# A change to a kernel

A Trainium2 kernel in Tile. Each change is traced through the code before it is run; then its result is given, and at the end why.

## The inputs

From the reference program:

~~~python
D_MODEL = 1024
BATCH = 1
SEQ = 1024
DEPTH = 2
N_A_LAYERS = DEPTH // 2
N_B_LAYERS = DEPTH - N_A_LAYERS
CONV_WIDTH = 31
FOX_HEADS = 16
FOX_HEAD_DIM = D_MODEL // FOX_HEADS
MEM_LEN = 256
MEM_HEADS = 4
MEM_HEAD_DIM = D_MODEL // MEM_HEADS
D_FF = 4 * D_MODEL
Q_BLOCK = 128
RMS_EPS = 1e-6
LN_EPS = 1e-5
kernel_name = "yoco_conformer_fox_hybrid"
_drawn_inputs = setup_inputs
def setup_inputs(seed: int = 0) -> dict:
    key = jax.random.key(seed)
    ks = iter(jax.random.split(key, 40))
    def nrm(shape, scale):
        return jax.random.normal(next(ks), shape, jnp.float32) * scale
    def gain(shape):
        return 1.0 + nrm(shape, 0.05)
    D = D_MODEL
    return {
        "x": nrm((BATCH, SEQ, D), 1.0),
        "mem": nrm((BATCH, MEM_LEN, D), 1.0),
        "norm_mix_g": gain((DEPTH, D)),
        "norm_mem_g": gain((DEPTH, D)),
        "norm_memsrc_g": gain((DEPTH, D)),
        "norm_ff_g": gain((DEPTH, D)),
        "mem_wq": nrm((DEPTH, D, D), D ** -0.5),
        "mem_wk": nrm((DEPTH, D, D), D ** -0.5),
        "mem_wv": nrm((DEPTH, D, D), D ** -0.5),
        "mem_wo": nrm((DEPTH, D, D), 0.5 * D ** -0.5),
        "ff_w1": nrm((DEPTH, D, D_FF), D ** -0.5),
        "ff_w2": nrm((DEPTH, D_FF, D), 0.5 * D_FF ** -0.5),
        "conv_pw1_w": nrm((N_A_LAYERS, D, 2 * D), D ** -0.5),
        "conv_pw1_b": nrm((N_A_LAYERS, 2 * D), 0.02),
        "conv_dw_w": nrm((N_A_LAYERS, CONV_WIDTH, D), CONV_WIDTH ** -0.5),
        "conv_dw_b": nrm((N_A_LAYERS, D), 0.02),
        "conv_ln_g": gain((N_A_LAYERS, D)),
        "conv_ln_b": nrm((N_A_LAYERS, D), 0.02),
        "conv_pw2_w": nrm((N_A_LAYERS, D, D), 0.5 * D ** -0.5),
        "conv_pw2_b": nrm((N_A_LAYERS, D), 0.02),
        "kv_norm_g": gain((D,)),
        "kvf_w": nrm((D, 2 * D + FOX_HEADS), D ** -0.5),
        "fgate_b": 3.0 + nrm((FOX_HEADS,), 0.5),
        "fox_wq": nrm((N_B_LAYERS, D, D), D ** -0.5),
        "fox_wo": nrm((N_B_LAYERS, D, D), 0.5 * D ** -0.5),
        "final_norm_g": gain((D,)),
    }
def setup_inputs(seed=0):
    import zlib
    import numpy as np
    out = dict(_drawn_inputs(seed))
    spreads = {}
    factors = {'norm_mix_g': 3.057,
     'norm_mem_g': 8.0,
     'norm_memsrc_g': 8.0,
     'conv_pw1_b': 7.631,
     'conv_dw_b': 4.435,
     'conv_ln_g': 3.036,
     'conv_ln_b': 8.0,
     'kv_norm_g': 6.351}
    for name, (base, spread) in spreads.items():
        noise = np.random.default_rng([zlib.crc32(name.encode()), seed]).standard_normal(out[name].shape)
        drawn = base * np.exp(spread * noise) if base else spread * noise
        out[name] = __import__('jax').numpy.asarray(drawn.astype(out[name].dtype))
    for name, factor in factors.items():
        out[name] = (out[name] * factor).astype(out[name].dtype)
    return out
~~~

## The kernel

This version passes the check below. Parts that the changes do not touch are left out, as marked.

~~~python
import math
from contextlib import ExitStack, contextmanager
from functools import partial
from collections import defaultdict, deque
from itertools import chain
import concourse.bass as bass
import concourse.tile as tile
from concourse import mybir
from concourse._compat import with_exitstack
from concourse.masks import make_causal_mask, make_identity
F32 = mybir.dt.float32
F32R = mybir.dt.float32r
AF = mybir.ActivationFunctionType
ALU = mybir.AluOpType
AX = mybir.AxisListType
PSUM = bass.MemoryType.PSUM
P = 128
D = 1024
S = 1024
NCH = D // P
HALF = 512
MEM = 256
MEM_HEADS = 4
FF = 4096
FFC = 1024
HEADS = 16
HD = 64
TAPS = 31
PAD = TAPS - 1
SMALL_FIRST = 4000
PROJECT_STEPS = 3
DELAYS = (3, 1)
HALVES = (slice(0, HALF), slice(HALF, S))
SEVEN = ("a11", "a12", "s2", "s1", "s3", "s4", "a22")
SEVEN_TURN = ("a11", "a12", "s2", "s3", "s1", "a22", "s4")
SEVEN_LAST = ("a11", "a12", "s2", "s1", "s4", "s3", "a22")
ENDING_FIRST = ("a11", "a12", "s2", "s1")
WEIGHT = {"a11": "b11", "a12": "b21", "s2": "t2", "s3": "t3", "s1": "t1", "a22": "t4", "s4": "b22"}
SUM = {"a11": 0, "a12": 0, "s2": 1, "s3": 1, "a22": 1, "s1": 2, "s4": 2}
SPLIT_FIRST = ("a11", "a12")
AHEAD = 4
ROWS = ((slice(0, HD), slice(HD, P)), (slice(HD, P), slice(0, HD)))
RMS_EPS = 1e-6
LN_EPS = 1e-5
COLS = {}
# ... lines 46 to 53 left out
NCOLS = _n
class Halves:
    def __init__(self, pool):
        self.tiles = [
            [pool.tile([P, HALF], F32, name=f"x{c}{t}") for t in range(2)] for c in range(NCH)
        ]
    def __getitem__(self, index):
        _, c, sl = index
        t = sl.start // HALF
        return self.tiles[c][t][:, sl.start - t * HALF : sl.stop - t * HALF]
@with_exitstack
def trunk(ctx, tc, a, out):
    nc = tc.nc
    act, dve, pool, pe = nc.scalar, nc.vector, nc.gpsimd, nc.tensor
    const = ctx.enter_context(tc.tile_pool(name="const", bufs=1))
    wp = ctx.enter_context(tc.tile_pool(name="w", bufs=2))
    dram = ctx.enter_context(tc.tile_pool(name="dram", bufs=1, space=bass.MemoryType.DRAM))
    par = const.tile([P, NCOLS], F32, name="par")
    nc.sync.dma_start(par, a["par"])
    ident = const.tile([P, P], F32, name="ident")
    make_identity(nc, ident)
    mean_col = const.tile([P, 1], F32, name="mean_col")
    dve.memset(mean_col, 1.0 / D)
    mhalf = const.tile([P, 8], F32, name="mhalf")
    dve.memset(mhalf, -0.5)
    def col(name, i):
        return par[:, COLS[name] + i : COLS[name] + i + 1]
    @contextmanager
    def in_order(engines=None):
        traced = nc.cur_bb.bb.instructions
        last = traced[-1]
        yield
        start = next(k for k in reversed(range(len(traced))) if traced[k] is last) + 1
        before = {}
        for i in traced[start:]:
            if engines and i.engine not in engines:
                continue
            if i.engine in before:
                tc.add_manual_dep(
# ... lines 93 to 98 left out
    def open_x():
        xp = xpool.enter_context(tc.tile_pool(name="x", bufs=1, side="right", reuse_waits="tile"))
        return Halves(xp)
    def load_x(x, src, sl):
        for c in range(NCH):
            nc.sync.dma_start(x[:, c, sl], src[:, c, sl])
    X = open_x()
    nrm = ctx.enter_context(tc.tile_pool(name="nrm", bufs=2))
    opool = ctx.enter_context(tc.tile_pool(name="ops", bufs=8))
    ps = ctx.enter_context(tc.tile_pool(name="ps", bufs=2, space=PSUM))
    def bank(p):
        return p.tile([P, HALF], F32, name="mm", tag="mm")
    def banks(n):
        return tc.tile_pool(name="pm", bufs=n, space=PSUM, reuse_waits="tile")
    def low(lo, src, hi):
        dve.tensor_tensor(lo, src, hi.bitcast(F32), op=ALU.subtract)
    def split(hi, lo, src):
        act.copy(hi, src)
        low(lo, src, hi)
    def token_mean(*accs):
        nb = accs[0].shape[-1] // P
        t = bank(ps)
        means = [t[:, i * nb : (i + 1) * nb] for i in range(len(accs))]
        for m, acc in zip(means, accs):
            for b in range(nb):
                pe.matmul(m[:, b : b + 1], acc[:, b * P : (b + 1) * P], mean_col, start=True, stop=True)
        return means
    def spread(v):
        nb = v.shape[-1]
        r = bank(ps)
        with tc.high_priority(offset=SMALL_FIRST):
            for b in range(nb):
                pe.matmul(
                    r[:, b * P : (b + 1) * P], v[:, b : b + 1].to_broadcast([P, P]), ident,
                    start=True, stop=True,
                )
        return r[:, : nb * P]
    def sum_of_squares(chunks):
        n = chunks[0].shape[-1]
        acc = nrm.tile([P, HALF], F32, name="acc", tag="t", bufs=4)[:, :n]
        for c, ch in enumerate(chunks):
            if c == 0:
                act.activation(acc, ch, AF.Square)
            else:
                sq = nrm.tile([P, HALF], F32, name="t", tag="t", bufs=4)[:, :n]
                act.activation(sq, ch, AF.Square)
                dve.tensor_tensor(acc, acc, sq, op=ALU.add)
        return acc
    def add_squares(acc, ch):
        sq = nrm.tile([P, HALF], F32, name="sq", tag="t", bufs=4)
        act.activation(sq, ch, AF.Square)
        if acc is None:
            return sq
        dve.tensor_tensor(acc, acc, sq, op=ALU.add)
        return acc
    def inverse_rms(chunks, eps):
        acc = sum_of_squares(chunks)
        with tc.high_priority(offset=SMALL_FIRST):
            return rms_of_sums([acc], eps)
    def rms_of_sums(accs, eps, name="r"):
        m, *rest = token_mean(*accs)
        nb = m.shape[-1]
        v = nrm.tile([P, 4], F32, name="v")[:, :nb]
        dve.tensor_scalar(v, m, eps, None, op0=ALU.add)
        for x in rest:
            dve.tensor_tensor(v, x, v, op=ALU.add)
        r = nrm.tile([P, 4], F32, name=name)[:, :nb]
        pool.tensor_tensor(r, v, mhalf[:, :nb], op=ALU.pow)
        return r
    def rmsnorm_split(tiles, chunks, gain=None, rb=None):
# ... lines 169 to 172 left out
        for c, ch in enumerate(chunks):
            t = nrm.tile([P, HALF], F32, name="h", tag="t", bufs=4)[:, :n]
# ... lines 175 to 184 left out
    def operand_tile(p):
        return p.tile([P, 2, 2, HALF], F32R, name="op", tag="op")
    def operands():
        return [
            [t[:, i].rearrange("p h n -> p (h n)") for i in range(2)]
            for t in (operand_tile(opool) for _ in range(NCH))
        ]
    def normalize(hs, gain, sl, rb=None):
        rmsnorm_split(
            [[y[:, sl] for y in h] for h in hs], [X[:, c, sl] for c in range(NCH)], gain, rb
        )
    def weights(src, gain=None):
        return loaded(raw_weights(src), gain)
    def raw_weights(src):
        raw = wp.tile([P, NCH, P], F32, name="raw", tag="raw", bufs=2)[:, :, : src.shape[-1]]
        nc.sync.dma_start(raw, src)
        return raw
    def loaded(raw, gain=None):
        n = raw.shape[-1]
        if gain:
            g = par[:, COLS[gain] : COLS[gain] + NCH].unsqueeze(2).to_broadcast([P, NCH, n])
            dve.tensor_tensor(raw, raw, g, op=ALU.mult)
        wh = wp.tile([P, NCH, P], F32R, name="wh", tag="wh")[:, :, :n]
        wl = wp.tile([P, NCH, P], F32R, name="wl", tag="wl")[:, :, :n]
        split(wh, wl, raw)
        return wh, wl
    def passes(a, b):
        return ((a[0], b[0]),) if len(a) == 1 else ((a[1], b[0]), (a[0], b[1]), (a[0], b[0]))
    def product(out_ps, terms):
        terms = [p for t in terms for p in passes(*t)]
        for i, (x, y) in enumerate(terms):
            pe.matmul(out_ps, x, y, start=i == 0, stop=i == len(terms) - 1)
    def by_weights(w, hs, sl):
        return [
            ([x[:, k, :] for x in w], [x[:, sl] for x in hs[k]]) for k in range(len(hs))
        ]
    def linear(pm, get, n, hs, evac, sls=HALVES):
        for m in range(n):
            w = get(m)
            for sl in sls:
                t = bank(pm)
                product(t, by_weights(w, hs, sl))
                evac(m, sl, t)
    def linear_by_halves(pm, get, n, hs, evac):
        for sl in HALVES:
            linear(pm, get, n, hs, evac, (sl,))
    def add_to_x(m, sl, t):
        dve.tensor_tensor(X[:, m, sl], t, X[:, m, sl], op=ALU.add)
    def conv_layer(pm, prep):
        with tc.tile_pool(name="conv", bufs=2) as cp:
# ... lines 235 to 237 left out
            def padded():
                u = cp.tile([P, 2, (PAD + S) // 2], F32, name="u")
                pool.memset(u[:, :, : PAD // 2], 0.0)
                return u
            pairs = tap_sums(cp)
            def layer_norm(s, acc):
                nm = nrm.tile([P, 4], F32, name="nm")
# ... lines 245 to 247 left out
                C = [X[:, m, HALVES[s]] for m in range(NCH)]
# ... lines 249 to 255 left out
            def add_x(m, sl, t):
                x = nrm.tile([P, HALF], F32, name="x", tag="t", bufs=4)
                nc.sync.dma_start(x, a["xT"][:, m, sl])
                dve.scalar_tensor_tensor(
                    X[:, m, sl], t, col("pw2_b", m), x, op0=ALU.add, op1=ALU.add
                )
            def gate_weights(m):
                return [weights(a["pw1"][2 * m + j]) for j in (1, 0)]
# ... lines 264 to 270 left out
            acc = [cp.tile([P, HALF], F32, name=f"acc{s}", bufs=1) for s in range(2)]
# ... lines 272 to 291 left out
            def get(m):
                if m in (3, 5):
                    split_ahead(*(("wk", "kv"), ("fox_wq", "mix1"))[m // 4])
                return weights(a["pw2"][m])
            linear(pm, get, NCH, ss, add_x)
    fox_first = {}
    def split_ahead(name, gain):
        parts = fox_first[name] = [dram.tile([P, NCH, P], F32, name=f"{name}{x}") for x in "hl"]
        for d, w in zip(parts, weights(a[name][0], gain)):
            nc.sync.dma_start(d, w.bitcast(F32))
    def gated_unit(pm, cp, m, ws, hs, u, sl):
        sg = cp.tile([P, HALF], F32, name="sg")
# ... lines 304 to 314 left out
    def tap_sums(cp):
        n = TAPS // 2
        w = par[:, COLS["dw_w"] : COLS["dw_w"] + NCH * TAPS].rearrange("p (m t) -> p m t", m=NCH)
        sums = cp.tile([P, NCH, n + 1], F32, name="sums", bufs=1)
        dve.tensor_copy(sums[:, :, n : n + 1], w[:, :, 2 * n :])
        two = w[:, :, : 2 * n].rearrange("p m (t s) -> p m t s", s=2)
        dve.tensor_tensor(sums[:, :, :n], two[:, :, :, 0], two[:, :, :, 1], op=ALU.add)
        return sums
    def convolve(cp, m, u, sums):
        n, k = S // 2, TAPS // 2
        even, odd = u[:, 0, :], u[:, 1, :]
        d0 = cp.tile([P, n + k], F32, name="d0")
        d1 = cp.tile([P, n + k - 1], F32, name="d1")
        dve.tensor_tensor(d0, even[:, : n + k], odd[:, : n + k], op=ALU.subtract)
        dve.tensor_tensor(d1, even[:, 1 : n + k], odd[:, : n + k - 1], op=ALU.subtract)
        both = cp.tile([P, n], F32, name="both")
# ... lines 331 to 346 left out
    mats = [
        (
            dram.tile([P, NCH, D], F32, name=f"mqk{layer}"),
            dram.tile([NCH, P, NCH, P], F32, name=f"mvo{layer}"),
# ... lines 351 to 355 left out
    def prep_pools(n):
        with tc.tile_pool(name="prep", bufs=2) as pp, tc.tile_pool(name="pps", bufs=n, space=PSUM) as pq:
            yield pp, pq
    def memory_matrices(pp, pq, layer):
        wq, wk, wv, wo = (a[f"mem_{n}{layer}"] for n in ("wq", "wk", "wv", "wo"))
        ad, vd = mats[layer]
        def get(src):
            raw = pp.tile([P, NCH, P], F32, name="praw", bufs=3)
            nc.sync.dma_start(raw, src)
            return raw
        mem = pp.tile([P, NCH, MEM], F32, name="mem", bufs=1)
        nc.sync.dma_start(mem, a["memT"])
        if layer == 0:
            r = inverse_rms([mem[:, c, :] for c in range(NCH)], RMS_EPS)
            rt = const.tile([P, MEM // P], F32, name="mem_r")
            rs = const.tile([P, MEM], F32, name="mem_rs")
# ... lines 372 to 374 left out
        for h in range(MEM_HEADS):
            kv = []
            for w, n in ((wk, "kt"), (wv, "vt")):
# ... lines 378 to 381 left out
                o = pp.tile([P, 2, MEM], F32, name=n, bufs=1)
# ... lines 383 to 394 left out
            for j in range(2):
                x = get(wq[h, j])
                for g in range(2):
                    t = bank(pq).rearrange("p (f m) -> p f m", f=2)
                    o = pp.tile([P, 4, P], F32, name="o").rearrange("p (f b) n -> p f (b n)", f=2)
# ... lines 400 to 409 left out
            for j in range(2):
                x = get(wo[h, j])
                for mc in range(2):
# ... lines 413 to 420 left out
                    o = pp.tile([P, 4, P], F32, name="o")
# ... lines 422 to 429 left out
    def mem_attention(layer):
        ad, vd = mats[layer]
        with (
            banks(4) as pm,
            tc.tile_pool(name="mps", bufs=2, space=PSUM, reuse_waits="tile") as pq,
            tc.tile_pool(name="mp", bufs=1) as pp,
            tc.tile_pool(name="mt", bufs=2) as tp,
        ):
            A = operands()
            for c in range(NCH):
                raw = wp.tile([P, NCH, P], F32, name="raw", tag="raw", bufs=2)
                nc.sync.dma_start(raw.rearrange("p k n -> p (k n)"), ad[:, c, :])
                split(*A[c], raw.rearrange("p k n -> p (k n)"))
            def scores(xs, sc, blk):
                scale = sc[:, blk : blk + 1]
                for g in range(2):
# ... lines 446 to 453 left out
                    p = tp.tile([P, HALF], F32, name="p", bufs=3)
                    mx = tp.tile([P, 2], F32, name="mx")
                    dve.reduce_max(mx, s.rearrange("p (h m) -> p h m", h=2), axis=AX.X)
                    nb = tp.tile([P, 2], F32, name="nb")
                    dve.tensor_scalar(nb, mx, scale, -1.0, op0=ALU.mult, op1=ALU.mult)
                    rs = tp.tile([P, 2], F32, name="rs")
# ... lines 460 to 469 left out
            def transposed(pt, blk, g, p):
                t = bank(pq)
                for i in range(4):
                    pe.transpose(t[:, i * P : (i + 1) * P], p[:, i * P : (i + 1) * P], ident)
                split(
                    *(x[:, 4 * g : 4 * g + 4, blk * P : (blk + 1) * P] for x in pt),
                    t.rearrange("p (k q) -> p k q", k=4),
                )
# ... lines 478 to 480 left out
            for sl in HALVES:
                scs.append(tp.tile([P, 16], F32, name="sc")[:, :4])
                r = inverse_rms([X[:, c, sl] for c in range(NCH)], RMS_EPS)
                dve.tensor_scalar(scs[-1], r, 1.0 / math.sqrt(D // MEM_HEADS), None, op0=ALU.mult)
            for sl, sc in zip(HALVES, scs):
                sums = None
                pt = [pp.tile([P, NCH, HALF], F32R, name=f"pt{x}") for x in "hl"]
                probs = [[x[:, k, :] for x in pt] for k in range(NCH)]
                xs = [[pp.tile([P, HALF], F32R, name=f"xs{x}{c}") for x in "hl"] for c in range(NCH)]
# ... lines 490 to 502 left out
                for m in range(NCH):
                    w, t = early[m] if m < len(early) else (weights(vd[m]), bank(pq))
                    rest = slice(half if m < len(early) else 0, HALF)
                    product(t[:, rest], by_weights(w, probs, rest))
                    add_to_x(m, sl, t)
# ... lines 508 to 512 left out
    def mlp(layer, firsts_r, seconds, copy=None, ending=None):
        w1, w2 = a[f"ff_w1{layer}"], a[f"ff_w2{layer}"]
        xs = dram.tile([P, NCH, S], F32, name=f"xs{layer}")
        UP = FF // 256
        ud = {
            x: dram.tile([P, 2, UP, HALF] if x in SPLIT_FIRST else [P, UP, HALF], F32, name=f"u{x}{layer}")
# ... lines 519 to 522 left out
        urgent, before, after = defaultdict(list), defaultdict(list), defaultdict(list)
        tags = ("wh", "wl", "raw")
        with (
            tc.tile_pool(name="more", bufs=6, reuse_waits="tile") as more,
            tc.tile_pool(name="mw", bufs=2, reuse_waits="tile") as pw,
            banks(6) as pm,
        ):
            def operand(x):
                ts = [operand_tile(opool if x in ENDING_FIRST else more) for _ in range(2)]
                return [(t[:, 0, i, :], t[:, 1, i, :]) for t in ts for i in range(2)], ts
            raw_tiles = [
                [pw.tile([P, NCH, P], F32, name=f"r{i}{j}", bufs=1) for j in range(2)] for i in range(2)
            ]
            def load_raw(g, j):
                if g < UP:
                    src = w1[g // 4 * 8 + g % 4 + 4 * j]
                else:
                    src = w2[(g - UP) // 4, g % 4 + 4 * j]
                r = raw_tiles[g % 2][j]
                nc.sync.dma_start(r, src)
                for i in range(2):
                    raws[g, f"b{i + 1}{j + 1}"] = r[:, 4 * i : 4 * i + 4, :]
            def combine(g, name):
                x, y = {"t1": ("b12", "b11"), "t2": ("b22", "t1"), "t3": ("b22", "b12"), "t4": ("b21", "t2")}[name]
                t = raws[g, "b12"] if name == "t3" else pw.tile([P, 4, P], F32, name="t", bufs=5)
                (dve if g in (2, 3, UP, UP + 1) else pool).tensor_tensor(t, raws[g, x], raws[g, y], op=ALU.subtract)
                raws[g, name] = t
            def fetch_high(n):
                w = wp.tile([P, NCH, P], F32R, name="w", tag=tags[len(highs) % 3], bufs=2)
                highs[n] = w[:, :4, :], w[:, 4:, :]
                act.copy(highs[n][0], raws[steps[n][:2]])
            def fetch_low(n):
                hi, lo = fetched[n] = highs[n]
                low(lo, raws[steps[n][:2]], hi)
            steps, again = [], {}
            for g in (1, 0):
                steps += [
                    (g, b, x, (g, c), pm)
                    for b, x, c in (("b11", "a11", "c11"), ("b21", "a12", "c11"), ("b12", "a11", "c12"), ("b22", "a12", "c12"))
                ]
            seconds_of = (("b11", "a21", "c21"), ("b12", "a21", "c22"), ("b21", "a22", "c21"), ("b22", "a22", "c22"))
            for b, x, c in seconds_of:
                again[len(steps)] = {"b11": 4, "b21": 5, "b12": 6, "b22": 7}[b]
                steps.append((0, b, x, (0, c), pm))
            for b, x, c in (seconds_of[k] for k in (0, 2, 1, 3)):
                steps.append((1, b, x, (1, c), ps))
            base = {}
            for g in range(2, 2 * UP, 2):
                base[g] = len(steps)
                for x in {UP - 2: SEVEN_TURN, UP: SEVEN, 2 * UP - 2: SEVEN_LAST}.get(g, SEVEN):
                    steps += [(g + i, WEIGHT[x], x, (g + i, SUM[x]), pm) for i in range(2)]
            end = base[2 * UP - 2] + 14
            fetches = [n for n in range(len(steps)) if n not in again]
            last_of = {s[3]: n for n, s in enumerate(steps)}
            def at(n, f, *args):
                before[n].append(partial(f, *args))
            def at_once(n, f, *args):
                urgent[n].append(partial(f, *args))
            def at_end(n, f, *args):
                after[n].append(partial(f, *args))
            def store_x(t):
                for c in range(NCH):
                    nc.sync.dma_start(xs[:, c, HALVES[t]], X[:, c, HALVES[t]])
            def normalized(c, t, rb, names):
                for k, x in zip((c, c + 4), names):
                    v = X[:, k, HALVES[t]]
                    dve.scalar_tensor_tensor(v, v, col(f"ff{layer}", k), rb, op0=ALU.mult, op1=ALU.mult)
                    act.copy(acts[x][c][0], v)
            def lows(c, t, names):
                for k, x in zip((c, c + 4), names):
                    hi, lo = acts[x][c]
                    low(lo, X[:, k, HALVES[t]], hi)
            second = {}
            def sum_second(c):
                (a11, y), (a12, z) = ([X[:, k, sl] for sl in HALVES] for k in (c, c + 4))
                for out, x1, op_, x2 in (
                    (z, y, ALU.add, z), (y, a11, ALU.subtract, y), (a11, z, ALU.subtract, a11), (a12, a12, ALU.subtract, a11),
                ):
                    dve.tensor_tensor(out, x1, x2, op=op_)
            def chunk_second(c):
                if c < 4:
                    normalized(c, 1, second["rb"], ("a21", "a22"))
                if c:
                    lows(c - 1, 1, ("a21", "a22"))
            def place(x, c):
                k, t = {"s1": (c + 4, 1), "s3": (c, 1), "s2": (c, 0), "s4": (c + 4, 0)}[x]
                return X.tiles[k][t]
            def highs_of_sums(c, names):
                for x in names:
                    act.copy(acts[x][c][0], place(x, c))
            def lows_of_sums(c, names):
                for x in names:
                    hi, lo = acts[x][c]
                    low(lo, place(x, c), hi)
                    free.append(place(x, c))
            def mean_second():
                second["r"] = rms_of_sums([seconds], RMS_EPS)
            def spread_second():
                second["rb"] = spread(second["r"])
            def open_operand(x):
                acts[x] = operand(x)[0]
            at_end(0, mean_second)
            at_end(1, spread_second)
            at(1, store_x, 1)
            for c in range(5):
                at(2 + c, chunk_second, c)
            for c in range(4):
                at(7 + 2 * c, sum_second, c)
                at(8 + 2 * c, highs_of_sums, c, ("s2", "s3"))
                at(9 + 2 * c, lows_of_sums, c, ("s2", "s3"))
                at(15 + c // 2, highs_of_sums, c, ("s1",))
                at(16 + c // 2, lows_of_sums, c, ("s1",))
            at(16, open_operand, "s4")
            for c in range(4):
                at(17 + c // 2, highs_of_sums, c, ("s4",))
                at(18 + c // 2, lows_of_sums, c, ("s4",))
            at(4, load_raw, 2, 0)
            at(5, load_raw, 2, 1)
            at(10, load_raw, 3, 0)
            at(12, load_raw, 3, 1)
            for g, b in base.items():
                late = g == UP
                if g > 2:
                    for i in range(2):
                        at(b - 13, load_raw, g + i, 0)
                        at(b - 6 + i + 2 * late, load_raw, g + i, 1)
                for i in range(2):
                    for t in ("t1", "t2"):
                        at(b - 2 + 2 * i if late else b - 1 if g + i == 3 else b - 4, combine, g + i, t)
                    at(b + i if late or g == 2 else b - 1, combine, g + i, "t3")
                at(b, combine, g, "t4")
                at(b + 1, combine, g + 1, "t4")
            uses = {}
            def tile_of(g, x):
                u[g, x] = free.popleft()
                uses[g, x] = 2 if x in SPLIT_FIRST else 1
                return u[g, x]
            def used(g, x):
                uses[g, x] -= 1
                if not uses[g, x]:
                    free.append(u.pop((g, x)))
            def squared_relu(v, src=None):
                act.activation(v, v if src is None else src, AF.Relu)
                act.activation(v, v, AF.Square)
            def rows(n):
                g, _, x, key, _ = steps[n]
                t = sums[key]
                m = u.get((g, "a21"))
                if x == "a11":
                    act.copy(tile_of(g, "a21"), t)
                elif x == "a12":
                    act.activation(tile_of(g, "a11"), t, AF.Relu)
                else:
                    q = {"s2": "a12", "s4": "a12", "s3": "a22", "s1": "a22", "a22": "a21"}[x]
                    v = u.get((g, q))
                    if v is None:
                        dve.tensor_tensor(tile_of(g, q), t, m, op=ALU.add)
                    else:
                        dve.tensor_tensor(v, t, v, op=ALU.add)
            def squares(n):
                g, _, x, key, _ = steps[n]
                order = [s[2] for s in steps[base[g - g % 2] : base[g - g % 2] + 14 : 2]]
                if x == "a12":
                    act.activation(u[g, "a11"], u[g, "a11"], AF.Square)
                elif x in ("s4", "a22", max(("s1", "s3"), key=order.index)):
                    squared_relu(u[g, {"s4": "a12", "a22": "a21"}.get(x, "a22")])
            def store(g, x):
                nc.sync.dma_start(ud[x][:, g, :], u[g, x])
                used(g, x)
            parts, hi_tiles = {}, {}
            TURN = ((UP - 2, "a12"), (UP - 1, "a12"))
            def high_inner(g, x):
                if (g, x) in TURN:
                    hi_tiles[g, x] = free.popleft()
                    hi = hi_tiles[g, x].bitcast(F32R)
                else:
                    hi = nrm.tile([P, HALF], F32R, name="uh", tag="t", bufs=4)
                parts[g, x] = hi, nrm.tile([P, HALF], F32R, name="ul", tag="t", bufs=4)
                act.copy(parts[g, x][0], u[g, x])
            def low_inner(g, x):
                hi, lo = parts.pop((g, x))
                low(lo, u[g, x], hi)
                for i, y in enumerate((hi, lo)):
                    nc.sync.dma_start(ud[x][:, i, g, :], y.bitcast(F32))
                if (g, x) in TURN:
                    free.append(hi_tiles.pop((g, x)))
                used(g, x)
            def split_inner_at(n, g, x):
                at(n, high_inner, g, x)
                at(n + 1, low_inner, g, x)
            def inner_sums(g, names, eng):
                for x in names:
                    x1, op_, x2 = {
                        "s1": ("a21", ALU.add, "a22"), "s2": ("s1", ALU.subtract, "a11"),
                        "s3": ("a11", ALU.subtract, "a21"), "s4": ("a12", ALU.subtract, "s2"),
                    }[x]
                    y1, y2 = u[g, x1], u[g, x2]
                    if x == "s3":
                        u[g, x], uses[g, x] = u.pop((g, "a21")), 1
                    else:
                        tile_of(g, x)
                    eng.tensor_tensor(u[g, x], y1, y2, op=op_)
                if "s4" in names:
                    for x in SPLIT_FIRST:
                        used(g, x)
            def store_rest(g):
                for x in ("a22", "s1", "s2", "s3", "s4"):
                    store(g, x)
            def first_outputs(g, names, square):
                for c in names:
                    x = "a" + c[1:]
                    if square:
                        act.activation(u[g, x], u[g, x], AF.Square)
                    else:
                        act.activation(tile_of(g, x), sums[g, c], AF.Relu)
            NEW = ("s1", "s2", "s3", "s4")
            at_end(15, first_outputs, 1, ("c11", "c12"), False)
            at(17, first_outputs, 1, ("c21", "c22"), False)
            at(18, first_outputs, 0, ("c11", "c12"), False)
            at(18, first_outputs, 1, ("c11", "c12", "c21", "c22"), True)
            at(19, first_outputs, 0, ("c21", "c22"), False)
            at(20, first_outputs, 0, ("c11", "c12", "c21", "c22"), True)
            for g, n in ((1, 20), (0, 23)):
                at(n, inner_sums, g, NEW, pool)
                at(n + 2, store_rest, g)
            for n, g, x in (
                (20, 1, "a11"), (21, 1, "a12"), (22, 0, "a11"), (23, 0, "a12"), (24, 2, "a11"), (25, 3, "a11"),
            ):
                split_inner_at(n, g, x)
            for g, b in base.items():
                if g >= UP:
                    continue
                last = g + 2 == UP
                for i in range(2):
                    for n in range(b + i, b + 14, 2):
                        at_once(n + 1, rows, n)
                        at_end(n + 1, squares, n)
                    if g > 2:
                        split_inner_at(b + 5 + i, g + i, "a11")
                    split_inner_at(b + (14 if last else 13) + i, g + i, "a12")
                    if not last:
                        at(b + 15 + i, inner_sums, g + i, NEW, pool)
                        at(b + 17 + 2 * i, store_rest, g + i)
                    else:
                        at(b + 13 + i, inner_sums, g + i, NEW[:2], dve)
                        at(b + 15 + i, inner_sums, g + i, NEW[2:], dve)
                        at(b + 16 + i, store_rest, g + i)
            back = {}
            def load_back(c, t):
                back[c, t] = nrm.tile([P, HALF], F32, name="x", tag="t", bufs=4)
                nc.sync.dma_start(back[c, t], xs[:, c, HALVES[t]])
            def add_back(c, t):
                v = X[:, c, HALVES[t]]
                pool.tensor_tensor(v, v, back[c, t], op=ALU.add)
            inner = {}
            def load_inner(f, x):
                inner[f, x], ts = operand(x)
                for j, t in enumerate(ts):
                    k = slice(4 * f + 2 * j, 4 * f + 2 * j + 2)
                    if x in SPLIT_FIRST:
                        for i in range(2):
                            nc.sync.dma_start(t[:, i].bitcast(F32), ud[x][:, i, k, :])
                    else:
                        nc.sync.dma_start(t[:, 1].bitcast(F32), ud[x][:, k, :])
                        inner[f, x, j] = t
            def high_of_inner(f, x, j):
                t = inner[f, x, j]
                act.copy(t[:, 0], t[:, 1].bitcast(F32))
            def low_of_inner(f, x, j):
                t = inner[f, x, j]
                low(t[:, 1], t[:, 1].bitcast(F32), t[:, 0])
            def add_first(g):
                for c, h in ((g + 4, 0), (g + 4, 1), (g, 1)):
                    c = X[:, c, HALVES[h]]
                    pool.tensor_tensor(c, c, firsts[g], op=ALU.add)
            def copy_first(g, n):
                firsts[g] = nrm.tile([P, HALF], F32, name="m", tag="t", bufs=4)
                act.copy(firsts[g], sums[steps[n][3]])
            def add_rows(n):
                g, _, x, key, _ = steps[n]
                f, g = (g - UP) // 4, g % 4
                c, h = {
                    "a12": (g, 0), "s2": (g + 4, 0), "s3": (g + 4, 1), "s1": (g + 4, 1), "a22": (g, 1), "s4": (g + 4, 0),
                }[x]
                v = X[:, c, HALVES[h]]
                if not f and x not in ("s4", "s3"):
                    free.remove(X.tiles[c][h])
                if f or x in ("s4", "s3"):
                    dve.tensor_tensor(v, sums[key], v, op=ALU.add)
                elif x == "a12":
                    act.copy(v, sums[key])
                else:
                    dve.tensor_tensor(v, sums[key], firsts[g], op=ALU.add)
                if f == 3 and copy is not None and x in ("a12", "s4", "s3", "a22"):
                    nc.sync.dma_start(copy[:, c, HALVES[h]], v)
            for f in range(4):
                lb = base[UP + 4 * f - 2]
                for k, x in enumerate(SEVEN if f else SEVEN_TURN):
                    at(lb + 2 * k + 2, load_inner, f, x)
                late = f == 0
                for x, ns in (
                    ("s2", (10, 12) if late else (8, 10)), ("s1", (14, 15) if late else (12, 13)), ("s3", (17, 18) if late else (16, 17)),
                    ("s4", (20, 21) if late else (19, 20)), ("a22", (22, 23)),
                ):
                    for j, n in enumerate(ns):
                        at(lb + n, high_of_inner, f, x, j)
                        at(lb + n + 1, low_of_inner, f, x, j)
            b = base[UP]
            for n in range(b, len(steps)):
                g, x = steps[n][0], steps[n][2]
                if x == "a11":
                    at_once(n + 1, copy_first, g % 4, n)
                    if g >= UP + 4:
                        at(n + 1, add_first, g % 4)
                else:
                    at_once(n + (({"a12": 4, "s2": 3}.get(x, 1)) if g < UP + 2 else 1), add_rows, n)
            for i in range(2 * NCH):
                at(b + 30 + 3 * i, load_back, i // 2, i % 2)
                at(b + 32 + 3 * i, add_back, i // 2, i % 2)
            accs, squared, apart = {}, {}, (3, 1) if ending is None else None
            def square(c, t):
                q = nrm.tile([P, HALF], F32, name="sq", tag="t", bufs=4)
                act.activation(q, X[:, c, HALVES[t]], AF.Square)
                if t in accs:
                    squared[c, t] = q
                else:
                    accs[t] = q
            def add_square(c, t):
                if (c, t) in squared and (c, t) != apart:
                    dve.tensor_tensor(accs[t], accs[t], squared[c, t], op=ALU.add)
            def mean_first():
                second["r"] = rms_of_sums([accs[0]], RMS_EPS)
            b = end - 14
            for t, c, n in (
                (0, 0, 1), (0, 4, 2), (0, 1, 3), (0, 5, 4), (0, 2, 5), (0, 3, 6), (1, 0, 7), (1, 1, 7), (1, 4, 8), (1, 5, 9),
                (0, 6, 9), (0, 7, 10), (1, 6, 11), (1, 7, 12), (1, 2, 13), (1, 3, 14),
            ):
                at(b + n, square, c, t)
                at(b + n + (n < 9), add_square, c, t)
            at_end(b + 10, mean_first)
            at_end(b + 11, spread_second)
            def begin_next():
                for n, f in ending(lambda: second["rb"]):
                    at(end - n, f)
            if ending is not None:
                at(b + 10, begin_next)
            with in_order():
                store_x(0)
                for g in (1, 0):
                    for j in range(2):
                        load_raw(g, j)
                rb = spread(firsts_r)
                for x in ("a11", "a12", "a21", "a22", "s2", "s3", "s1"):
                    open_operand(x)
                for c in range(5):
                    if c < 4:
                        normalized(c, 0, rb, ("a11", "a12"))
                    if c:
                        lows(c - 1, 0, ("a11", "a12"))
                for n in fetches[:AHEAD]:
                    fetch_high(n)
                    fetch_low(n)
                    if n == 1:
                        add_squares(seconds, X[:, NCH - 1, HALVES[1]])
                for n in range(len(steps) + 1):
                    for f in chain(urgent[n], before[n]):
                        f()
                    for m, done, f in ((n + AHEAD + 1, highs, fetch_high), (n + AHEAD, fetched, fetch_low)):
                        while len(done) < len(fetches) and fetches[len(done)] <= m:
                            f(fetches[len(done)])
                    if n < len(steps):
                        g, _, x, key, p = steps[n]
                        first = key not in sums
                        if first:
                            sums[key] = bank(p)
                        ops = acts[x] if g < UP else inner[(g - UP) // 4, x]
                        w = fetched[again.get(n, n)]
                        terms = [q for k in range(4) for q in passes([y[:, k, :] for y in w], ops[k])]
                        for i, (y, z) in enumerate(terms):
                            pe.matmul(
                                sums[key], y, z, start=first and i == 0,
                                stop=n == last_of[key] and i == len(terms) - 1, skip_group_check=True,
                            )
                    for f in after[n]:
                        f()
        return second["rb"], [accs[1]] + [q for k, q in squared.items() if k == apart]
    def start_fox(rb, hs, ws):
        h = {}
        def load(name, x):
            w = wp.tile([P, NCH, P], F32R, name=f"w{x}", tag=f"w{x}")
            nc.sync.dma_start(w.bitcast(F32), fox_first[name]["hl".index(x)])
            if x == "h":
                ws.append([w])
            else:
                ws[-1].append(w)
        def first(c):
            if c == 0:
                hs.extend(operands())
            h[c] = nrm.tile([P, HALF], F32, name="h", tag="t", bufs=4)
            dve.tensor_tensor(h[c], X[:, c, HALVES[0]], rb(), op=ALU.mult)
            act.copy(hs[c][0][:, HALVES[0]], h[c])
        def second(c):
            hi, lo = (y[:, HALVES[0]] for y in hs[c])
            low(lo, h.pop(c), hi)
        todo = [(first, 0)]
        for c in range(1, NCH):
            todo += [(first, c), (second, c - 1)]
        todo.append((second, NCH - 1))
        at = [2] * 4 + [1] * 4 + [0] * (len(todo) - 8)
        loads = ((4, "wk", "h"), (4, "wk", "l"), (2, "fox_wq", "h"), (1, "fox_wq", "l"))
        return [(n, partial(load, w, x)) for n, w, x in loads] + [(n, partial(*f)) for n, f in zip(at, todo)]
    def fox_layer(xd, hs, ws, seconds):
        nonlocal X, xpool
        cd = dram.tile([HEADS, S], F32, name="cd")
        od = dram.tile([NCH, P, S], F32, name="od")
        rd = [dram.tile([2, 8, P], F32, name=f"rd{m}") for m in range(NCH)]
        early = {}
        with (
            banks(4) as pm,
            tc.tile_pool(name="fs", bufs=2, space=PSUM, reuse_waits="tile") as p2,
        ):
            with in_order({mybir.EngineType.PE, mybir.EngineType.DVE, mybir.EngineType.Activation}):
                wf = nrm.tile([P, NCH, 3 * HEADS], F32R, name="wf2", bufs=1)
                dve.memset(wf.bitcast(F32), 0.0)
                raw = nrm.tile([P, NCH, HEADS], F32, name="wf", tag="t", bufs=4)
                nc.sync.dma_start(raw, a["wf"])
                g = par[:, COLS["kv"] : COLS["kv"] + NCH].unsqueeze(2).to_broadcast([P, NCH, HEADS])
                dve.tensor_tensor(raw, raw, g, op=ALU.mult)
                split(wf[:, :, :HEADS], wf[:, :, 2 * HEADS :], raw)
                for i, w in enumerate(ws):
                    early[i] = bank(pm)
                    product(early[i], by_weights(w, hs, HALVES[0]))
                    if i == 0:
                        r = rms_of_sums(seconds, RMS_EPS)
                rb = spread(r)
                early["gate"] = bank(pm)
                gate_product(early["gate"], wf, hs, HALVES[0])
                normalize(hs, None, HALVES[1], rb)
                ws.append(weights(a["wv"][0], gain="kv"))
            xpool.close()
            xpool = ExitStack()
            with tc.tile_pool(name="fa", bufs=2) as bp:
                attend(bp, p2, pm, ws, wf, hs, early, cd, od, rd)
        hs = operands()
        def outputs(m, sl):
            if m < NCH - 1:
                o = nrm.tile([P, HALF], F32, name="o", tag="t", bufs=4)
                nc.sync.dma_start(o, od[m, :, sl])
            else:
                o = divided(dve, od, rd, m, sl)
            split(*(x[:, sl] for x in hs[m]), o)
        def get(m):
            return weights(a["fox_wo"][m])
        def add_first(m, sl, t):
            add_to_x(m, sl, t)
            if m < NCH // 2:
                for k in (2 * m, 2 * m + 1):
                    outputs(k, HALVES[1])
            else:
                for k in (2 * m - NCH, 2 * m + 1 - NCH):
                    nc.sync.dma_start(X[:, k, HALVES[1]], xd[:, k, HALVES[1]])
        for m in range(NCH):
            outputs(m, HALVES[0])
        X = open_x()
        load_x(X, xd, HALVES[0])
        with banks(6) as pm:
            linear(pm, get, NCH, hs, add_first, HALVES[:1])
            linear(pm, get, NCH, hs, add_to_x, HALVES[1:])
    def divided(engine, od, rd, m, sl):
        o = nrm.tile([P, HALF], F32, name="o", tag="t", bufs=4)
        nc.sync.dma_start(o, od[m, :, sl])
        r = nrm.tile([P, HALF], F32, name="ri", tag="t", bufs=4)
        for i in range(2):
            blocks = rd[m][i : i + 1, sl.start // P : sl.stop // P, :]
            nc.sync.dma_start(
                r[i * HD : (i + 1) * HD, :], blocks.rearrange("h b q -> h (b q)").to_broadcast([HD, HALF])
            )
        engine.tensor_tensor(o, o, r, op=ALU.mult)
        return o
    def gate_product(t, wf, hs, sl):
        for k in range(NCH):
            for i, x in enumerate(hs[k]):
                pe.matmul(t[: 3 * HEADS, :], wf[:, k, :], x[:, sl], start=k + i == 0, stop=k + i == NCH)
    def attend(bp, p2, pm, ws, wf, hs, early, cd, od, rd):
        mask = bp.tile([P, P], F32, name="mask", bufs=1)
        make_causal_mask(nc, mask, mask_val=1e30)
        tiles = {}
        project = projections(bp, ws, hs, tiles, early)
        gates = forget_gates(bp, wf, hs, cd, early)
        next(gates)
        while len(tiles) < 2:
            next(project)
            next(gates, None)
        late = []
        def inverse_sums(pair, rs):
            dve.reciprocal(rs, rs)
            t = bank(pm)[:16, :P]
            pe.transpose(t, rs, ident)
            o = nrm.tile([P, HALF], F32, name="ro", tag="t", bufs=4)[:16, :P]
            act.copy(o, t)
            act.dma_start(rd[pair].rearrange("h b q -> (h b) q"), o)
        def run(late):
            later = []
            for n, f in late:
                if n == 0:
                    f = f()
                    if f:
                        later.append((DELAYS[1], f))
                else:
                    later.append((n - 1, f))
            return later
        for head in range(HEADS):
            cj = bp.tile([P, S], F32, name="cj")
            nc.sync.dma_start(cj, cd[head : head + 1, :].to_broadcast([P, S]))
            if head % 2 == 0:
                rs = bp.tile([P, 16], F32, name="rs")
            for b in range(8):
                while head not in tiles:
                    next(project)
                k = head % 2 * 8 + b
                x = attention_scores(bp, p2, tiles[head], b, cj, mask, rs[:, k : k + 1])
                late.append((DELAYS[0], partial(attention_transposes, bp, pm, tiles[head], head, b, x, od)))
                late = run(late)
                for _ in range(3):
                    next(project, None)
                if head >= 2 and head % 2 == 0 and b in (5, 7):
# ... lines 1049 to 1057 left out
    def forget_gates(bp, wf, hs, cd, early):
        fb = bp.tile([HEADS, 32], F32, name="fb", bufs=1)[:, :1]
        nc.sync.dma_start(fb, a["fb"])
        z, e, w = (bp.tile([P, S], F32, name="x", bufs=DELAYS[0] + 1)[:HEADS, :] for _ in range(3))
        cn = bp.tile([P, S], F32, name="cj")[:HEADS, :]
# ... lines 1063 to 1085 left out
        yield
        dve.scalar_tensor_tensor(z, z, 0.0, cn, op0=ALU.min, op1=ALU.subtract)
        yield
        dve.tensor_tensor_scan(cn, z, z, 0.0, op0=ALU.add, op1=ALU.bypass)
        nc.sync.dma_start(cd, cn)
    def projections(bp, ws, hs, tiles, early):
# ... lines 1092 to 1094 left out
        for j, (pair, _, _, put) in enumerate(order):
            if put is put_keys:
                ks = [bp.tile([P, S], F32R, name=f"kh{i}") for i in range(2)]
                kl = [bp.tile([P, S], F32R, name=f"kl{i}", tag="kl", bufs=3) for i in range(2)]
                for i, (_, other) in enumerate(ROWS):
                    pool.memset(kl[i][other, :].bitcast(F32), 0.0)
                qs = [bp.tile([P, S], F32R, name=f"qs{i}") for i in range(2)]
                vs = [bp.tile([P, 8, P], F32R, name=f"vs{i}", bufs=1) for i in range(2)]
            to = {put_keys: (ks, kl), put_queries: (qs,), put_values: (vs,)}[put]
            w = ws.pop(0)
            if 1 < j < len(order) - 1:
                p, src, gain, _ = order[j + 1]
                ws.append(weights(src[p], gain=gain))
            for sl in HALVES:
                if j < 2 and sl.start == 0:
                    t = early[j]
                else:
                    t = bank(ps)
                    terms = [p for x in by_weights(w, hs, sl) for p in passes(*x)]
                    for n, (x, y) in enumerate(terms):
                        pe.matmul(t, x, y, start=n == 0, stop=n == len(terms) - 1)
                        if n == 8 and late:
                            late.pop()()
# ... lines 1118 to 1126 left out
    def put_keys(bp, sl, t, ks, kl):
        for i, (mine, other) in enumerate(ROWS):
            split(ks[i][mine, sl], kl[i][mine, sl], t[mine, :])
            nc.sync.dma_start(ks[i][other, sl].bitcast(F32), ks[i][mine, sl].bitcast(F32))
    def put_queries(bp, sl, t, qs):
        q = bp.tile([P, HALF], F32, name="q", tag="qv")
        act.activation(q, t, AF.Copy, scale=-1.0 / math.sqrt(HD))
        for i, (mine, other) in enumerate(ROWS):
            split(qs[i][mine, sl], qs[i][other, sl], q[mine, :])
    def put_values(bp, sl, t, vs):
        v = bp.tile([P, HALF], F32, name="v", tag="qv")
        act.copy(v, t)
        def transposed():
            t = bank(ps)
            for j in range(4):
                pe.transpose(t[:, j * P : (j + 1) * P], v[:, j * P : (j + 1) * P], ident)
            t4 = t.rearrange("p (b h d) -> p b h d", b=4, h=2)
            for i in range(2):
                o = vs[i][:, sl.start // P : sl.stop // P, :]
                split(o[:, :, :HD], o[:, :, HD:], t4[:, :, i, :])
        return transposed
    def attention_scores(bp, p2, tiles, b, cj, mask, rs):
        kh, kl, qs, _, _ = tiles
        n = (b + 1) * P
        x = bp.tile([P, S], F32, name="x", bufs=DELAYS[0] + 1)
        qb = qs[:, b * P : (b + 1) * P]
        mn = 3e38
        for j in range(0, n, HALF):
            sl = slice(j, min(j + HALF, n))
            last = sl.stop == n
            s = bank(p2)[:, : sl.stop - j]
# ... lines 1158 to 1161 left out
            m = bp.tile([P, 1], F32, name=f"mn{j}", bufs=4)
            dve.tensor_tensor_reduce(x[:, sl], s, cj[:, sl], 1.0, mn, ALU.add, ALU.min, m)
            mn = m
        act.activation(x[:, :n], x[:, :n], AF.Exp, bias=mn, scale=-1.0, accum_out=rs)
        return x
    def attention_transposes(bp, pm, tiles, head, b, x, od):
# ... lines 1168 to 1170 left out
        if qi == 0:
            groups[b] = [
                [bp.tile([P, 4, 2 * P], F32R, name=f"pt{x}", bufs=3) for x in "hl"] for _ in range(0, nk, 4)
            ]
        pts = groups[b - qi]
        for g, pt in enumerate(pts):
            w = min(4, b + 1 - 4 * g)
            if w <= 0:
                continue
# ... lines 1180 to 1187 left out
    def attention_output(bp, pm, vs, pts, nk, head, b, od):
# ... lines 1189 to 1194 left out
        ol = bp.tile([HD, 2 * P], F32, name="ol")
# ... lines 1196 to 1204 left out
    xd = dram.tile([P, NCH, S], F32, name="xd")
# ... lines 1206 to 1209 left out
    for sl in HALVES:
# ... lines 1211 to 1214 left out
        if others:
            rs = nrm.tile([P, HALF], F32, name="rs", tag="t", bufs=4)
            act.copy(rs, rb)
        for c in range(NCH):
            y = X[:, c, sl]
            if c < len(others):
                pool.tensor_tensor(y, y, rs, op=ALU.mult)
            else:
# ... lines 1223 to 1227 left out
    def features(v):
        return np.asarray(v).reshape(-1, P).T
    def pieces(w, kc=8, width=P):
        w = np.asarray(w)
        k, n = w.shape
        v = w.reshape(k // (kc * P), kc, P, n // width, width).transpose(0, 3, 2, 1, 4)
        return np.ascontiguousarray(v[0] if v.shape[0] == 1 else v)
    def by_head(w):
        v = np.asarray(w).reshape(MEM_HEADS, 2, P, 2, 4, P).transpose(0, 3, 2, 1, 4, 5)
        return np.ascontiguousarray(v.reshape(MEM_HEADS, 2, P, NCH, P))
# ... lines 1238 to 1266 left out
def kernel(**inputs):
# ... lines 1268 to 1272 left out
    args = {
        n: nc.dram_tensor(f"in_{n}", v.shape, mybir.dt.from_np(v.dtype), kind="ExternalInput").ap()
        for n, v in arr.items()
    }
    out = nc.dram_tensor("out_y", (P, NCH, S), F32, kind="ExternalOutput").ap()
# ... lines 1278 to 1283 left out
~~~

## The check

Each version is built for the chip and then run in the instruction-level simulator with its race detector on. The run must end, and the outputs must be finite and agree with the reference within bounds. A version can fail by a data race, a semaphore race, a deadlock, NaN or inf, wrong values, a read of memory that it has not written, or a refusal by the build. The simulator fills memory that was never written with NaN and refuses most reads of bytes that still belong to an earlier tile. Tile gives a tile its slot at its first write; tiles of one tag take their slots in the order in which the code first writes them, while other ready work may be reordered; a deadlock over slots is found when the kernel is built.

## Change 1, to the kernel above

~~~diff
--- before.py
+++ after.py
@@ -887,7 +887,9 @@
                 for n in range(len(steps) + 1):
                     for f in chain(urgent[n], before[n]):
                         f()
+                    most = base[UP] + 3 + max(0, n - base[UP]) if abs(n - base[UP]) < 2 else len(steps)
                     for m, done, f in ((n + AHEAD + 1, highs, fetch_high), (n + AHEAD, fetched, fetch_low)):
+                        m = min(m, most)
                         while len(done) < len(fetches) and fetches[len(done)] <= m:
                             f(fetches[len(done)])
                     if n < len(steps):
~~~

### Trace

1. The diff has one hunk, in the step loop of `mlp`.
 - The new line computes `most` from `n`, `base[UP]` and `len(steps)`.
 - The line `m = min(m, most)` caps how far `fetch_high` and `fetch_low` run ahead.
 - No shape or pool changes. What moves is when `highs[n]` (tags wh/wl/raw of `wp`, bufs=2 each) is written and when `raws[...]` is read. Those are `raw_tiles` and the `pw` tiles `t`, bufs=5.

2. Numbers. `UP = FF // 256` = 16. The steps before `base[2]` are 8 + 4 + 4 = 16, and each pair adds 14, so `base[16]` = 16 + 7·14 = 114. The condition holds for n = 113, 114, 115, where `most` is 117, 117, 118. Elsewhere `most` is `len(steps)`, which no fetch index reaches.
 - n=113: high up to 117 (before: 118), low up to 117 (unchanged).
 - n=114: high up to 117 (before: 119), low up to 117 (before: 118).
 - n=115: high up to 118 (before: 120), low up to 118 (before: 119).
 - n=116: high up to 121, low up to 120, as before.

3. Is `fetched[again.get(n, n)]` present at every step? Steps 114 to 117 are fetched by n=113, step 118 at n=115, and steps 119 and 120 at n=116. Each precedes its matmul, and `highs[n]` precedes `fetched[n]` because the high tuple comes first in the loop. No key is missing.

4. Does a raw tile get overwritten before a delayed fetch? `at(b - 13, load_raw, g + i, 0)` for g=18 (b=128) runs at n=115 and refills the j=0 tiles, which hold b11 and b21 of groups 16 and 17. Their fetches are a11 (114, 115) and a12 (116, 117), all complete at n=113. The t4 combines at 114 and 115 also read b21; they were appended in the iteration for g=16, ahead of the loads appended for g=18. This closes.

5. Which reads were delayed? With `SEVEN`, steps 118 and 119 are s2 of groups 16 and 17, and `WEIGHT["s2"]` is t2. So the high and low fetches of t2 moved. For step 118, high goes from 113 to 115 and low from 114 to 115. Both now stand after `before[115]`, because the urgent/before loop runs first in each trip.

6. Does the tag `t` in `pw` still have a slot for each combine? `t = raws[g, "b12"] if name == "t3" else pw.tile([P, 4, P], F32, name="t", bufs=5)` takes a slot for t1, t2 and t4. The pair 14/15 ends with a22 at steps 110 and 111, whose low fetches fall at n=106 and 107, so all five slots are free by n=112. For g=16, `late` is true:
 - n=112: t1(16), t2(16), two slots.
 - n=114: t3(16) in place, t1(17), t2(17), t4(16), making five slots.
 - n=115: t3(17) in place, then `at(b + 1, combine, g + 1, "t4")`, a sixth tile t4(17).

7. What has been released before t4(17)? t1(16) waits for the s1 fetch of step 120 and t1(17) for step 121. t4(16) waits for a22, step 126. t2(17) waits for its own t4 combine and step 119. Only t2(16) can be the one. Its readers are the t4(16) combine at n=114 and the two fetches of step 118. Before the change the last was `low` at n=114, so the slot was free at n=115. Now both fetches come after the t4(17) combine in the code.

8. Could scheduling carry the fetch ahead of the combine? The combine of group 17 is on the Vector engine through `dve if g in (2, 3, UP, UP + 1) else pool`. `low` is `dve.tensor_tensor`, also there. The loop runs under `with in_order():` with no engine list, whose printed lines add a manual dependency when an engine already appears in `before`. Part of `in_order` is left out, but the visible lines chain instructions per engine. The combine therefore precedes `low(118)`, while its slot needs `low(118)` to have finished. The other four tiles have later fetches too, also behind it on the same engine, so no alternative slot exists.

9. Do the `wp` weights add anything? Tags rotate by `len(highs) % 3` in unchanged order, and fetches occur later relative to matmuls, which only eases slot reuse there. This closes.

10. Weighing: the cycle of step 8 depends on fixed program order and a count of six tiles against five slots, so it holds on every schedule. Stale raw data and missing keys were ruled out. The forecast is a deadlock over the `t` slots, found as the kernel is built, at the t4 combine of group 17.

Verdict before the run: it deadlocks (chance of passing: 4 in 100).

### Result

The version deadlocked.

~~~text
DeadlockException: Deadlock detected!
Tile t_7548 (needed by I-7549, InstTensorTensor from kernel.py::548) is waiting for a slot of tag 't' (without tag= or offset=, a tile's tag is its name) of pool 'mw' (bufs=5); all of that tag's slots are held by t_7468, t_7470, t_7515, t_7517, t_7519.
If the tiles on a line above must be live at the same time, raise bufs= for their tag or give some of them another tag.
  line 1280, in kernel: with tile.TileContext(nc) as tc:
~~~

## Trying a fix

Steps 6 to 8 found this fault. The needed t_7548 is t4(17), the sixth `t` tile of pool 'mw' (bufs=5), asked for at n=115; the five tiles named as holders are t1 and t2 of groups 16 and 17 and t4(16), with `low(118)` still behind the combine.

~~~diff
--- before.py
+++ after.py
@@ -645,5 +645,5 @@
                 if g > 2:
                     for i in range(2):
-                        at(b - 13, load_raw, g + i, 0)
+                        at(b - 13 + (g == UP + 2), load_raw, g + i, 0)
                         at(b - 6 + i + 2 * late, load_raw, g + i, 1)
                 for i in range(2):
@@ -652,5 +652,5 @@
                     at(b + i if late or g == 2 else b - 1, combine, g + i, "t3")
                 at(b, combine, g, "t4")
-                at(b + 1, combine, g + 1, "t4")
+                at(b + 1 + late, combine, g + 1, "t4")
             uses = {}
             def tile_of(g, x):
~~~

The t4 combine of group 17 moves to n=116, behind both fetches of step 118 at n=115, so t2(16) can free its slot. Refills of the j=0 raw tiles move to n=116 too and are appended after that combine, so b21 of group 17 is still intact. Their first reader is the fetch for step 128 at n=123, and t4(17) is first fetched at n=122. The cap and the five slots stay. The remaining risk is a second wait hidden behind this one. Chance of passing: 92 in 100.

The patched version passed the check.

The run confirms the two hunks together; neither was tested alone, and the patched version was not run on a chip. The patch cures the slot fault and keeps the whole cap. It gives up one trip: the t4 combine of group 17 and the j=0 refills for groups 18 and 19 now stand at n=116. Letting step 118 be fetched at n=114 is another place, at the cost of part of the cap.

## Why change 1 failed

The rule is in the message: five live tiles fill the tag, so the read that frees one must precede the write of a sixth. Before the change, `fetch_low(118)` ran at n=114, ahead of the combine at n=115, and so freed the slot of t2 of group 16. That order alone protected these lines, because `in_order()` keeps the Vector engine's instructions as the code writes them.

On a chip. The build stops while the instructions are being ordered, so no program exists and nothing reaches a chip.

The trace in hindsight. The forecast of the trace was right, and steps 6 to 8 decided it. Step 6 is false in "The pair 14/15 ends with a22 at steps 110 and 111": group 14 uses `SEVEN_TURN`, so the pair ends with `s4` at 112 and 113. That weight is `b22`, a raw tile; a22 is the last reader of a `t` tile, so the slots are still free by n=112. Step 8 rested on the partly left-out `in_order`, and the deadlock bears its reading out. The trace named no second fault, and the patched version showed none.

To carry over. When a change delays a prefetch in a loop whose instructions are kept in program order, count the live tiles of each tag the prefetch reads and check that the read releasing a slot still stands before the write that needs it.
